# A change to a kernel

A Trainium2 kernel in Tile. Each change is traced through the code before it is run; then its result is given, and at the end why.

## The inputs

From the reference program:

~~~python
D_MODEL = 1024
BATCH = 1
SEQ = 512
DEPTH = 1
CONV_CH = 512
CONV_WIDTH = 31
N_HEADS = 8
N_KV_HEADS = 2
HEAD_DIM = 64
WINDOW = 128
ATTN_BLOCK = 128
N_GROUPS = 4
EXPERTS_PER_GROUP = 8
N_EXPERTS = N_GROUPS * EXPERTS_PER_GROUP
EXPERT_TOP_K = 2
D_FF_EXPERT = 512
MOE_BLOCK = 128
NORM_EPS = 1e-6
Q_DIM = N_HEADS * HEAD_DIM
KV_DIM = N_KV_HEADS * HEAD_DIM
IN_COLS = 2 * CONV_CH + Q_DIM + 2 * KV_DIM + 2 * D_MODEL
GDN_HEADS = 4
GDN_HEAD_DIM = 128
GDN_WIDTH = GDN_HEADS * GDN_HEAD_DIM
GDN_CONV = 4
GDN_CHUNK = 64
NSA_HEADS = 8
NSA_KV_GROUPS = 2
NSA_GROUP_HEADS = NSA_HEADS // NSA_KV_GROUPS
NSA_HEAD_DIM = 64
NSA_WIDTH = NSA_HEADS * NSA_HEAD_DIM
NSA_KV_WIDTH = NSA_KV_GROUPS * NSA_HEAD_DIM
CMP_BLOCK = 32
CMP_STRIDE = 16
CMP_HIDDEN = 128
SEL_BLOCK = 64
SEL_COUNT = 16
WINDOW_2 = 512
Q_BLOCK = 128
ROPE_THETA = 500000.0
ROPE_DIM = NSA_HEAD_DIM // 4
FORCED_SCORE = 1000.0
NEG_INF = -1e30
FFN_HIDDEN = -(-8 * D_MODEL // (3 * 256)) * 256
def setup_inputs(seed=0):
    out = dict(first_inputs(seed))
    for name, value in second_inputs(seed + 1).items():
        if name != "x":
            out[name + "_2"] = value
    return out
def setup_inputs(seed=0):
    import zlib
    import numpy as np
    out = dict(_drawn_inputs(seed))
    spreads = {}
    factors = {'g_mix': 3.058,
     'ln_conv_b': 3.007,
     'sinks': 4.038,
     'b_group': 8.911,
     'b_expert': 3.918,
     'mix_norm_gain_2': 4.753,
     'gdn_out_norm_gain_2': 7.884,
     'cmp_pos_k_2': 64.0,
     'cmp_pos_v_2': 64.0,
     'ffn_norm_gain_2': 13.988,
     'b_dw': 3.466}
    for name, (base, spread) in spreads.items():
        noise = np.random.default_rng([zlib.crc32(name.encode()), seed]).standard_normal(out[name].shape)
        drawn = base * np.exp(spread * noise) if base else spread * noise
        out[name] = jnp.asarray(drawn.astype(out[name].dtype))
    for name, factor in factors.items():
        out[name] = (out[name] * factor).astype(out[name].dtype)
    return out
~~~

## The kernel

This version passes the check below. Parts that the changes do not touch are left out, as marked.

~~~python
from collections import deque
import numpy as np
import concourse.bass as bass
import concourse.tile as tile
from concourse import mybir
F32 = mybir.dt.float32
F32R = mybir.dt.float32r
BF16 = mybir.dt.bfloat16
AF = mybir.ActivationFunctionType
ALU = mybir.AluOpType
AX = mybir.AxisListType
PSUM = bass.MemoryType.PSUM
P = 128
S = 512
D = 1024
NT = S // P
KD = D // P
EPS = 1e-6
NEG = -1e30
def _constants():
    c = {}
    k = np.arange(P)
# ... lines 23 to 40 left out
    same = (k[:, None] // 64) == (k[None, :] // 64)
# ... lines 42 to 70 left out
    for half in range(2):
# ... lines 72 to 76 left out
_CONST = _constants()
_CORDER = ["ident", "before", "slots", "desc", "swa_bias",
           "ones4", "sel4", "cum", "same", "lev", "dup", "rot", "gmask", "nmask", "cmask", "cvis", "cos", "sin"]
_COFF = {}
# ... lines 81 to 84 left out
_NC = _o
_PV = {}
# ... lines 87 to 91 left out
_RV = {}
# ... lines 93 to 101 left out
    def cols(a):
        return np.ascontiguousarray(a.reshape(-1, P).T)
# ... lines 104 to 131 left out
class Net:
    def __init__(self, tc, I, O, dbg=None):
        self.tc, self.nc, self.I, self.O = tc, tc.nc, I, O
        self.dbg = dbg or {}
        self.n = 0
        self.flip = 0
        self.in_b = False
        self.wflip = 0
        self.bg = deque()
        self.plan, self.ready, self.begun, self.timers, self.look = deque(), deque(), deque(), [], 2
    def nm(self, s):
        self.n += 1
        return f"{s}_{self.n}"
    def tap(self, name, ap):
        if name in self.dbg:
            self.nc.sync.dma_start(out=self.dbg[name], in_=ap)
    def ps(self):
        return self.psp.tile([P, 512], F32, tag="ps", name=self.nm("ps"))
    def ck(self, shape, dt=F32):
        return self.ckp.tile(shape, dt, tag="ck", name=self.nm("ck"))
    def small(self, shape, tag, dt=F32, bufs=None):
        return self.smp.tile(shape, dt, tag=tag, name=self.nm(tag), bufs=bufs)
    def split(self, src, K):
        nc = self.nc
        w = self.ck([P, 2, 8, P], F32R)
        wh, wl = w[:, 0], w[:, 1]
        h, l = wh[:, :K], wl[:, :K]
        if len(src.shape) == 4:
            h = h.rearrange("p k (g d) -> p k g d", g=src.shape[2])
            l = l.rearrange("p k (g d) -> p k g d", g=src.shape[2])
        nc.scalar.activation(out=h, in_=src, func=AF.Copy)
        self.wsub(l, src, h)
        return wh, wl
    def split_pair(self, srcs):
        nc = self.nc
        w = self.ck([P, 2, 8, P], F32R)
        wh, wl = w[:, 0], w[:, 1]
        for g, src in enumerate(srcs):
            d = slice(g * 64, (g + 1) * 64)
            nc.scalar.activation(out=wh[:, :, d], in_=src, func=AF.Copy)
            self.wsub(wl[:, :, d], src, wh[:, :, d])
        return wh, wl
    def wsub(self, out, src, h):
        self.wflip = (self.wflip + 1) % 3
        e = self.nc.gpsimd if self.wflip != 0 else self.nc.vector
        e.tensor_tensor(out=out, in0=src, in1=h.bitcast(F32), op=ALU.subtract)
    def cols(self, wv, c0, n, cw=256, load=None):
        box = {}
        load = load or self.chunk
        def tile_(i):
            per = cw // P
            if i % per == 0:
                box["w"] = load(wv, c0 + i * P, min(cw, (n - i) * P))
            j = i % per
            return self.split(box["w"][:, :, j * P:(j + 1) * P], wv.shape[1])
        return [lambda i=i: tile_(i) for i in range(n)]
    def qcols(self, wv, c0):
        box = {}
        def tile_(r):
            if r == 0:
                box["w"] = [self.chunk(wv, c0), self.chunk(wv, c0 + 256)]
            return self.split_pair([w[:, :, r * 64:(r + 1) * 64] for w in box["w"]])
        return [lambda r=r: tile_(r) for r in range(4)]
    def rows4(self, wv, c0, cw):
        t = self.ck([P, 4, cw])
        for g in range(2):
            self.nc.sync.dma_start(out=t[g * 64:(g + 1) * 64], in_=wv.v[g, :, :, c0:c0 + cw])
        return t
    def fill_w(self):
        while self.plan and len(self.ready) < 1 + self.look:
            self.ready.append(self.plan.popleft()())
    def next_w(self):
        self.fill_w()
        return self.ready.popleft()
    def after(self, n, fn):
        self.timers.append([n, fn])
    def tick(self):
        due = []
        for t in self.timers:
            t[0] -= 1
        while True:
            i = next((i for i, t in enumerate(self.timers) if t[0] <= 0), None)
            if i is None:
                return
            self.timers.pop(i)[1]()
    def settle(self):
        while self.timers:
            self.timers.pop(0)[1]()
    def proj(self):
        if self.begun:
            return self.begun.popleft()
        w = self.next_w()
        p = self.ps()
        self.mm3(p[:w[0].shape[-1]], *w, self.xh, self.xl, KD)
        return p
    def begin(self, n):
        ws = [self.next_w() for _ in range(n)]
        ps = [self.ps() for _ in range(n)]
        def half(i):
            c = slice(i * 256, i * 256 + 256)
            for w, p in zip(ws, ps):
                self.mm3(p[:w[0].shape[-1], c], *w, self.xh, self.xl, KD, cols=c)
        def finish():
            half(1)
            self.begun.extend(ps)
        half(0)
        return finish
    def branch(self, ah, al):
        w = self.next_w()
        p = self.ps()
        self.mm3(p, *w, ah, al, 4)
        return p
    def mm3(self, ps, wh, wl, xh, xl, K, cols=slice(None)):
        mm = self.nc.tensor.matmul
        part = cols != slice(None)
        for k in range(K):
            mm(ps, wh[:, k], xh[:, k, cols], start=k == 0, stop=False, skip_group_check=part)
            mm(ps, wh[:, k], xl[:, k, cols], start=False, stop=False, skip_group_check=part)
            mm(ps, wl[:, k], xh[:, k, cols], start=False, stop=k == K - 1, skip_group_check=part)
    def hilo(self, src, h, l, scale=None, bias_engine=None):
        nc = self.nc
        if scale is None:
            nc.scalar.activation(out=h, in_=src, func=AF.Copy)
            nc.vector.tensor_tensor(out=l, in0=src, in1=h.bitcast(F32), op=ALU.subtract)
        else:
            nc.scalar.activation(out=h, in_=src, func=AF.Copy, scale=scale)
            nc.vector.scalar_tensor_tensor(out=l, in0=src, scalar=scale, in1=h.bitcast(F32),
                                           op0=ALU.mult, op1=ALU.subtract)
    def evac(self, out, in_):
        self.flip ^= 1
        if self.flip:
            self.nc.scalar.activation(out=out, in_=in_, func=AF.Copy)
        else:
            self.nc.vector.tensor_copy(out=out, in_=in_)
    def sumsq(self, x, scratch):
        ss = self.small([P, 1], "ss", bufs=4)
        self.nc.scalar.activation(out=scratch, in_=x, func=AF.Square, accum_out=ss)
        return ss
    def inv_rms(self, ss, width=D, r=None):
        v = self.small(list(ss.shape), "v%d" % ss.shape[-1], bufs=4)
        self.nc.vector.tensor_scalar(out=v, in0=ss, scalar1=1.0 / width, scalar2=EPS, op0=ALU.mult, op1=ALU.add)
        if r is None:
            r = self.small(list(ss.shape), "r%d" % ss.shape[-1], bufs=4)
        return self.rsqrt(v, r)
    def new_x(self):
        h = [self.ck([P, 4, 512], F32R) for _ in range(2)]
        l = [self.ck([P, 4, 512], F32R) for _ in range(2)]
        self.xh, self.xl = Seg(h), Seg(l)
    def turn(self, xs, t):
        for c in range(2):
            pt = self.ps()
            for k in range(4):
                kk = c * 4 + k
                self.nc.tensor.transpose(pt[:, k * P:(k + 1) * P], xs[:, kk * P:(kk + 1) * P], self.ident)
            ts = slice(t * P, (t + 1) * P)
            self.hilo(pt.rearrange("p (k q) -> p k q", k=4), self.xh.t[c][:, :, ts], self.xl.t[c][:, :, ts])
    def rows_of(self, n):
        t = self.ck([P, 2, D])
        self.nc.sync.dma_start(out=t, in_=self.I[n].rearrange("o (a d) -> o a d", a=2).to_broadcast([P, 2, D]))
        return t
    def rsqrt(self, v, r):
        nc = self.nc
        t = self.small(list(v.shape), "nt%d" % v.shape[-1])
        nc.scalar.activation(out=r, in_=v, func=AF.Sqrt)
        nc.vector.reciprocal(out=r, in_=r)
        nc.vector.tensor_tensor(out=t, in0=r, in1=r, op=ALU.mult)
        nc.vector.tensor_tensor(out=t, in0=t, in1=v, op=ALU.mult)
        nc.vector.tensor_scalar(out=t, in0=t, scalar1=-0.5, scalar2=1.5, op0=ALU.mult, op1=ALU.add)
        nc.vector.tensor_tensor(out=r, in0=r, in1=t, op=ALU.mult)
        return r
    def masks(self):
# ... lines 303 to 307 left out
        for i, n in enumerate(("gmask", "nmask")):
            self.c[n] = self.cp.tile([P, P], BF16, name="c_" + n)
            nc.gpsimd.tensor_copy(out=self.c[n], in_=t[:, i * P:(i + 1) * P])
        self.c["ident"] = self.cp.tile([P, P], BF16, name="identb")
        nc.gpsimd.tensor_copy(out=self.c["ident"], in_=self.ident)
        cm = self.cp.tile([P, 160], F32, name="cmask")
        nc.gpsimd.tensor_copy(out=cm, in_=t[:, 2 * P:])
        self.c["cmask"], self.c["cvis"] = cm[:, :128], cm[:, 128:160]
    def pv(self, n):
        o, w = _PV[n]
        return self.pvt[:, o:o + w]
    def rv(self, n):
        o, w = _RV[n]
        return self.rvt[:, o:o + w]
    def cst(self, n):
        o, w = _COFF[n]
        return self.I["cst"][:, o:o + w]
    def run(self):
        tc, nc, I = self.tc, self.nc, self.I
        from contextlib import ExitStack
        with ExitStack() as es:
            self.es = es
            self.cp = es.enter_context(tc.tile_pool(name="const", bufs=1))
            self.ckp = es.enter_context(tc.tile_pool(name="ck", bufs=19))
            self.psp = es.enter_context(tc.tile_pool(name="psum", bufs=8, space=PSUM))
            self.h = self.cp.tile([P, NT, D], F32, name="h")
            self.ident = self.cp.tile([P, P], F32, name="ident")
# ... lines 335 to 340 left out
            self.ones = self.cp.tile([P, P], F32, name="ones")
            nc.gpsimd.memset(self.ones, 1.0)
            self.eps = self.cp.tile([P, 1], F32, name="eps")
            nc.gpsimd.memset(self.eps, EPS)
            with tc.tile_pool(name="small_a", bufs=3) as self.smp:
                self.phase_a()
            with tc.tile_pool(name="small_r", bufs=1) as self.smp:
                self.moe_route()
            with tc.tile_pool(name="small_m", bufs=2) as self.smp:
                self.moe()
            self.tap("h2", self.h)
            with tc.tile_pool(name="const_b", bufs=1) as self.cbp, tc.tile_pool(name="small_b", bufs=2) as self.smp:
                self.phase_b()
            with tc.tile_pool(name="small_f", bufs=3) as self.smp:
                self.ffn()
    def more_loads(self):
        tc, nc, I = self.tc, self.nc, self.I
        rows = I["rows_a"].rearrange("o (a d) -> o a d", a=2)
        for t in range(2, NT):
            nc.sync.dma_start(out=self.h[:, t], in_=I["x"][t * P:(t + 1) * P])
        self.pvt = self.cp.tile([P, _pv_n], F32, name="pvt")
        nc.sync.dma_start(out=self.pvt, in_=I["pv"])
        self.rvt = self.cp.tile([P, _rv_n], F32, name="rvt")
        nc.sync.dma_start(out=self.rvt, in_=I["rv"].to_broadcast([P, _rv_n]))
        self.route_c = self.cp.tile([P, 128 + 64 + 32], F32, name="route_c")
        nc.sync.dma_start(out=self.route_c, in_=I["cst"][:, _COFF["before"][0]:_COFF["before"][0] + 224])
        self.router = self.cp.tile([P, 8, 36], F32, name="router")
# ... lines 368 to 373 left out
    def later(self, fn):
        self.bg.append(fn)
    def pump(self, n=10 ** 9):
        while self.bg and n > 0:
            self.bg.popleft()()
            n -= 1
    def chunk(self, wv, c0, cw=256):
        t = self.ck([P, wv.shape[1], cw])
        self.nc.sync.dma_start(out=t, in_=wv[:, :, c0:c0 + cw])
        return t
    def phase_a(self):
        nc, I = self.nc, self.I
# ... lines 386 to 398 left out
        for t2 in range(2):
# ... lines 400 to 418 left out
        for r_ in range(4):
# ... lines 420 to 429 left out
        def conv_gate(c):
            sgs[c] = self.gate_tile()
        def tap(c, o):
            def go():
                if o == 0:
                    nc.vector.tensor_scalar(out=y[:, c], in0=v[:, c], scalar1=wdw[:, c, 30:31],
                                            scalar2=self.pv("b_dw")[:, c:c + 1], op0=ALU.mult, op1=ALU.add)
                else:
                    nc.vector.scalar_tensor_tensor(out=y[:, c, o:], in0=v[:, c, :512 - o], scalar=wdw[:, c, 30 - o:31 - o],
                                                   in1=y[:, c, o:], op0=ALU.mult, op1=ALU.add)
            return go
        def conv_a(c):
            pa = self.proj()
            nc.vector.tensor_tensor(out=v[:, c], in0=pa, in1=sgs.pop(c), op=ALU.mult)
            for o in range(31):
                self.later(tap(c, o))
# ... lines 446 to 483 left out
    def gate_tile(self):
        pg = self.proj()
        sg = self.small([P, 512], "sg", bufs=6)
        self.nc.scalar.activation(out=sg, in_=pg, func=AF.Sigmoid)
        return sg
    def swa(self, q, kv, fill):
        nc, I = self.nc, self.I
        mm = nc.tensor.matmul
        kT = kv[:, 0]
        V = kv[:, 2].rearrange("p (t c) -> p t c", t=NT)
# ... lines 494 to 497 left out
        po = {}
        def scores(qb, r2):
            nk = 128 if qb == 0 else 256
            k0 = max(qb - 1, 0) * P
# ... lines 502 to 525 left out
        def values(qb, r2, s):
# ... lines 527 to 530 left out
            for b in range(nb):
# ... lines 532 to 534 left out
                PT = self.small([P, 512], "PT", bufs=2)
# ... lines 536 to 558 left out
    def conv_norm(self, y):
# ... lines 560 to 575 left out
        nc.scalar.activation(out=rs, in_=pvv, func=AF.Sqrt, scale=1.0 / 512, bias=self.eps)
        nc.vector.reciprocal(out=rs, in_=rs)
        yh = self.ck([P, 4, 512], F32R)
        yl = self.ck([P, 4, 512], F32R)
        for c in range(4):
            nc.vector.tensor_tensor(out=y[:, c], in0=y[:, c], in1=rs, op=ALU.mult)
            nc.scalar.activation(out=y[:, c], in_=y[:, c], func=AF.Silu, scale=self.pv("ln_conv_g")[:, c:c + 1],
                                 bias=self.pv("ln_conv_b")[:, c:c + 1])
            self.hilo(y[:, c], yh[:, c], yl[:, c])
# ... lines 585 to 587 left out
        nc, I = self.nc, self.I
        def gu(i):
            for n in ("w_gate", "w_up"):
                for kk in range(2):
                    for e in (2 * i, 2 * i + 1):
                        yield (n, e, kk), I[n][e].rearrange("(p k) f -> p k f", p=P)[:, kk * 4:kk * 4 + 4]
        def dn(i):
            for jj in range(2):
                for e in (2 * i, 2 * i + 1):
                    yield ("w_down", e, jj), I["w_down"][e].rearrange("(p j) f -> p j f", p=P)[:, jj * 2:jj * 2 + 2]
# ... lines 598 to 604 left out
    def prefetch(self, upto):
        while self.loaded < upto:
            if next(self.loads, "end") == "end":
                break
    def start_moe(self):
        self.xnh = [self.ck([P, 2, 8, P], F32R) for _ in range(2)]
        self.xnl = [self.ck([P, 2, 8, P], F32R) for _ in range(2)]
        self.lg = self.cp.tile([P, NT, 36], F32, name="lg")
        self.tk = {}
    def tokens(self, t):
        nc = self.nc
        if t % 2 == 0:
            self.tk[t // 2] = {"x": self.ck([P, 2, 8, P]), "xT": self.ck([P, 2, 8, P]), "ss": self.small([P, 2], "ss2"),
                               "r": self.cp.tile([P, 2], F32, name=self.nm("rt"))}
        k = self.tk[t // 2]
        x = k["x"][:, t % 2]
        nc.scalar.activation(out=k["xT"][:, t % 2].rearrange("p k q -> p (k q)"), in_=self.h[:, t], func=AF.Square,
                             accum_out=k["ss"][:, t % 2:t % 2 + 1])
        nc.vector.tensor_tensor(out=x.rearrange("p k q -> p q k"), in0=self.h[:, t].rearrange("p (q k) -> p q k", k=8),
                                in1=self.rows[:, 1].rearrange("p (q k) -> p q k", k=8), op=ALU.mult)
    def logits(self, t):
        nc = self.nc
# ... lines 627 to 631 left out
        if t % 2 == 1:
            self.inv_rms(kk["ss"], r=kk["r"])
        for c in range(2):
            pt = self.ps()
# ... lines 636 to 638 left out
            if c:
                nc.scalar.activation(out=o, in_=i, func=AF.Copy)
            else:
                nc.vector.tensor_copy(out=o, in_=i)
        pl = self.ps()
        for k in range(KD):
            mm(pl[:36, :P], self.router[:, k], xT[:, k], start=k == 0, stop=k == KD - 1)
        lT = self.small([36, P], "lT", bufs=2)
        nc.vector.tensor_copy(out=lT, in_=pl[:36, :P])
# ... lines 648 to 654 left out
        for u in range(2):
            x, r, xh = kk["x"][:, u], kk["r"][:, u:u + 1], self.xnh[t // 2][:, u]
            nc.scalar.activation(out=x, in_=x, func=AF.Copy, scale=r)
            nc.scalar.activation(out=xh, in_=x, func=AF.Copy)
            nc.gpsimd.tensor_tensor(out=self.xnl[t // 2][:, u], in0=x, in1=xh.bitcast(F32), op=ALU.subtract)
    def moe_route(self):
        nc, I = self.nc, self.I
        mm = nc.tensor.matmul
        tt, ts_ = nc.vector.tensor_tensor, nc.vector.tensor_scalar
        U = self.route_c[:, 0:128]
        slots = self.route_c[:, 128:192]
        desc = self.route_c[:, 192:224]
        self.route(self.lg, U, slots, desc)
    def moe(self):
        D_prev = None
        quad = {}
        self.gather(0, quad)
        for i in range(16):
            self.prefetch(12 * i + 8 + 8)
            hm = self.gate_up(i, quad[i // 2])
            if i % 2 == 0:
                self.gather_back(i // 2, quad)
                if i < 14:
                    self.gather(i // 2 + 1, quad)
            if D_prev is not None:
                self.down(i - 1, D_prev, quad[(i - 1) // 2])
                if i % 2 == 0:
                    self.combine(quad.pop((i - 1) // 2), [0, 1])
            D_prev = hm
        self.combine(quad[7], [0])
        self.start_b()
        self.down(15, D_prev, quad[7])
        self.overflow()
        self.block2(quad.pop(7))
    def route(self, lg, U, slots, desc):
        nc = self.nc
        mm = nc.tensor.matmul
        tt, ts_ = nc.vector.tensor_tensor, nc.vector.tensor_scalar
        def bc(a, n):
            return a[:, :, None].to_broadcast([P, a.shape[1], n])
        def first_max(v, m, n):
            hot = self.small([P, NT, n], "hot%d" % n, bufs=4)
            tt(out=hot, in0=v, in1=bc(m, n), op=ALU.is_ge)
            tt(out=hot, in0=hot, in1=desc[:, None, :n].to_broadcast([P, NT, n]), op=ALU.mult)
            b = self.small([P, NT], "hm")
            nc.vector.tensor_reduce(out=b, in_=hot, axis=AX.X, op=ALU.max)
            tt(out=hot, in0=hot, in1=bc(b, n), op=ALU.is_equal)
            return hot
# ... lines 703 to 709 left out
        nc.vector.tensor_reduce(out=pg, in_=ge, axis=AX.X, op=ALU.add)
        nc.vector.reciprocal(out=pg, in_=pg)
        ghot = first_max(gl, gm, 4)
        pen = self.small([P, NT, 4], "pen")
        ts_(out=pen, in0=ghot, scalar1=-1.0, scalar2=-NEG, op0=ALU.add, op1=ALU.mult)
        el = self.small([P, NT, 32], "el")
        tt(out=el.rearrange("p t (g e) -> p t g e", g=4), in0=lg[:, :, 4:36].rearrange("p t (g e) -> p t g e", g=4),
# ... lines 717 to 727 left out
        w1 = self.small([P, NT], "w1")
        ts_(out=w1, in0=e2, scalar1=1.0, scalar2=None, op0=ALU.add)
        nc.vector.reciprocal(out=w1, in_=w1)
        tt(out=w1, in0=w1, in1=pg, op=ALU.mult)
        tt(out=e2, in0=e2, in1=w1, op=ALU.mult)
        M = self.small([P, NT, 32], "M")
        tt(out=M, in0=hot1, in1=hot2, op=ALU.add)
        C = self.small([P, NT, 32], "C")
# ... lines 736 to 741 left out
        self.wt = wt = self.cp.tile([P, NT, 32], F32, name="wt")
# ... lines 743 to 745 left out
        self.pos = pos = self.cp.tile([P, NT, 32], F32, name="pos")
        nc.vector.scalar_tensor_tensor(out=pos, in0=pr[:, :128].rearrange("p (t e) -> p t e", t=NT), scalar=1.0, in1=M,
                                       op0=ALU.add, op1=ALU.mult)
        ts_(out=pos, in0=pos, scalar1=-1.0, scalar2=None, op0=ALU.add)
        self.slots = slots
        pc = self.ps()
# ... lines 752 to 755 left out
        self.full = self.cp.tile([P, 1], mybir.dt.int32, name="full")
        nc.vector.tensor_copy(out=self.full, in_=full)
        self.tap("pos", pos)
        self.tap("wt", wt)
    def overflow(self):
        nc, tc, I = self.nc, self.tc, self.I
        mm, tt = nc.tensor.matmul, nc.vector.tensor_tensor
        full = nc.values_load(self.full[0:1, 0:1], min_val=0, max_val=S)
        with tc.If(full > 64):
            over = self.small([P, NT, 32], "over", bufs=1)
            nc.vector.tensor_scalar(out=over, in0=self.pos, scalar1=64.0, scalar2=None, op0=ALU.is_ge)
            tt(out=over, in0=over, in1=self.wt, op=ALU.mult)
            left = self.small([P, 1], "left", bufs=1)
            nc.vector.memset(left, 32.0)
            xT = [self.ck([P, 4, 512]) for _ in range(2)]
            for t2 in range(2):
                x = self.ck([P, 2, 8, P])
                tt(out=x, in0=self.xnh[t2].bitcast(F32), in1=self.xnl[t2].bitcast(F32), op=ALU.add)
                for k in range(KD):
                    pt = self.ps()
                    for t in range(2):
                        nc.tensor.transpose(pt[:, t * P:(t + 1) * P], x[:, t, k], self.ident)
                    self.evac(xT[k // 4][:, k % 4, t2 * 256:t2 * 256 + 256], pt[:, :256])
            with tc.For_i(0, 32, 1) as e:
                hot = self.small([P, 32], "hot", bufs=1)
                nc.vector.tensor_scalar(out=hot, in0=self.route_c[:, 192:224], scalar1=left, scalar2=None, op0=ALU.is_equal)
                sel = self.small([P, NT, 32], "sel", bufs=1)
                tt(out=sel, in0=over, in1=hot[:, None, :].to_broadcast([P, NT, 32]), op=ALU.mult)
                wc = self.small([P, NT], "wc", bufs=1)
                nc.vector.tensor_reduce(out=wc, in_=sel, axis=AX.X, op=ALU.add)
                nc.vector.tensor_scalar(out=left, in0=left, scalar1=-1.0, scalar2=None, op0=ALU.add)
                wv = {n: I[n][bass.ds(e, 1)].rearrange("o (p k) f -> p (o k) f", p=P) for n in ("w_gate", "w_up")}
                wd = I["w_down"][bass.ds(e, 1)].rearrange("o (j p) f -> p (o j) f", p=P)
                hT = self.ck([P, 4, 512])
                for j in range(4):
                    w = self.ck([P, 2, KD, P])
                    pp = [self.ps() for _ in range(2)]
                    for i, n in enumerate(("w_gate", "w_up")):
                        nc.sync.dma_start(out=w[:, i], in_=wv[n][:, :, j * P:(j + 1) * P])
                        for k in range(KD):
                            mm(pp[i], w[:, i, k], xT[k // 4][:, k % 4], start=k == 0, stop=k == KD - 1)
                    nc.scalar.activation(out=hT[:, j], in_=pp[0], func=AF.Silu)
                    tt(out=hT[:, j], in0=hT[:, j], in1=pp[1], op=ALU.mult)
                for half in range(2):
                    fs = slice(half * 512, half * 512 + 512)
                    w = self.ck([P, 4, 512])
                    nc.sync.dma_start(out=w, in_=wd[:, :, fs])
                    for t in range(NT):
                        p = self.ps()
                        for j in range(4):
                            mm(p, hT[:, j, t * P:(t + 1) * P], w[:, j], start=j == 0, stop=j == 3)
                        nc.vector.scalar_tensor_tensor(out=self.h[:, t, fs], in0=p, scalar=wc[:, t:t + 1], in1=self.h[:, t, fs],
                                                       op0=ALU.mult, op1=ALU.add)
    def gather(self, qd, quad):
        nc = self.nc
        mm = nc.tensor.matmul
        es = slice(4 * qd, 4 * qd + 4)
        oh = self.small([P, NT, 4, 64], "oh", F32R)
        for t in range(NT):
            nc.vector.tensor_tensor(out=oh[:, t], in0=self.pos[:, t, es, None].to_broadcast([P, 4, 64]),
                                    in1=self.slots[:, None, :].to_broadcast([P, 4, 64]), op=ALU.is_equal)
        xg = self.ck([P, 8, 256])
        for k2 in range(4):
# ... lines 819 to 825 left out
            self.evac(xg[:, 2 * k2:2 * k2 + 2], pg.rearrange("p (k s) -> p k s", k=2))
        quad[qd] = {"xg": xg, "oh": oh}
    def gather_back(self, qd, quad):
        nc = self.nc
        oh = quad[qd]["oh"]
        ohT = self.small([P, 2, 512], "ohT", F32R)
        ws = self.small([P, 2], "ws")
        for j in range(2):
            ohw = self.small([P, NT, 2, 64], "ohw", bufs=1)
            e0 = 4 * qd + 2 * j
            nc.gpsimd.tensor_tensor(out=ohw, in0=oh[:, :, 2 * j:2 * j + 2].bitcast(F32),
                                    in1=self.wt[:, :, e0:e0 + 2, None].to_broadcast([P, NT, 2, 64]), op=ALU.mult)
            pt = self.ps()
            for t in range(NT):
                nc.tensor.transpose(pt[:, t * P:(t + 1) * P], ohw[:, t].rearrange("p e s -> p (e s)"), self.ident)
            nc.vector.tensor_reduce(out=ws[:, j:j + 1], in_=pt, axis=AX.X, op=ALU.add)
            nc.vector.tensor_scalar(out=ohT[:, j], in0=pt, scalar1=0.0, scalar2=None, op0=ALU.is_gt)
        quad[qd].update(ohT=ohT, ws=ws)
    def gate_up(self, i, q):
        nc = self.nc
# ... lines 846 to 861 left out
        return hm
    def down(self, i, hm, q):
        nc = self.nc
        mm = nc.tensor.matmul
        pt = self.ps()
        for j in range(4):
            nc.tensor.transpose(pt[:, j * P:(j + 1) * P], hm[:, j], self.ident)
        hT = self.small([P, 4, P], "hT")
        self.evac(hT, pt.rearrange("p (j s) -> p j s", j=4))
        py = [self.ps() for _ in range(2)]
        for jj in range(2):
            w = [self.chunks.pop(("w_down", 2 * i + a, jj)) for a in range(2)]
            for j in range(2):
                for half in range(2):
                    for a in range(2):
                        ss = slice(a * 64, a * 64 + 64)
                        mm(py[half][ss], hT[:, jj * 2 + j, ss], w[a][:, j, half * 512:half * 512 + 512],
                           start=jj == 0 and j == 0, stop=jj == 1 and j == 1, skip_group_check=True)
        if i % 2 == 0:
            q["yh"] = self.ck([P, 2, D], F32R)
            q["yl"] = self.ck([P, 2, D], F32R)
        for half in range(2):
            fs = slice(half * 512, half * 512 + 512)
            self.hilo(py[half], q["yh"][:, i % 2, fs], q["yl"][:, i % 2, fs], scale=q["ws"][:, i % 2:i % 2 + 1])
    def combine(self, q, pairs, done=None):
        nc = self.nc
        mm = nc.tensor.matmul
        for t in range(NT):
            for half in range(2):
                fs = slice(half * 512, half * 512 + 512)
                pc = self.ps()
                for j in pairs:
                    l = q["ohT"][:, j, t * P:(t + 1) * P]
                    mm(pc, l, q["yh"][:, j, fs], start=j == pairs[0], stop=False)
                    mm(pc, l, q["yl"][:, j, fs], start=False, stop=j == pairs[-1])
                nc.vector.tensor_tensor(out=self.h[:, t, fs], in0=self.h[:, t, fs], in1=pc, op=ALU.add)
            if done:
                done(t)
    def s2(self, shape=(P, 512), dt=F32):
        return self.small(list(shape), "s2", dt, bufs=9)
    def start_b(self):
        nc, I = self.nc, self.I
        self.c = c = dict(self.c)
        n0, n1 = _COFF["ones4"][0], _COFF["rot"][0] + P
        cb = self.ck([P, n1 - n0])
        nc.sync.dma_start(out=cb, in_=I["cst"][:, n0:n1])
        for n in ("ones4", "sel4", "cum", "same", "lev", "dup", "rot"):
            o, w = _COFF[n]
            c[n] = cb[:, o - n0:o - n0 + w]
        self.rows = self.rows_of("rows_b")
        self.wi2 = I["w_in_2"].rearrange("(k p) f -> p k f", p=P)
        wi = self.wi2
        self.plan.append(self.misc_w)
        self.plan.extend(self.cols(wi, 0, 12))
        for i in range(3):
            self.plan.extend(self.cols(wi, 2568 + i * 256, 2))
        self.plan.extend(self.qcols(wi, 2056) + self.cols(wi, 1536, 4))
        ga, wa = self.cols(wi, 3360, KD), self.cols(I["w_branch_gdn_2"].rearrange("(k p) f -> p k f", p=P), 0, KD, 512)
        for f in range(KD):
            self.plan.extend([ga[f], wa[f]])
        gb, wb = self.cols(wi, 4384, KD), self.cols(Rows4(I["w_branch_nsa_2"]), 0, KD, 512, self.rows4)
        self.plan.extend(gb[:2])
        for f in range(KD):
            self.plan.extend(gb[f + 2:f + 3] + [wb[f]])
    def misc_w(self):
        nc = self.nc
        raw = self.ck([P, 8, 32])
        nc.sync.dma_start(out=raw, in_=self.I["w_misc"])
        w = self.ck([P, 2, 8, 32], F32R)
        nc.scalar.activation(out=w[:, 0], in_=raw, func=AF.Copy)
        nc.vector.tensor_tensor(out=w[:, 1], in0=raw, in1=w[:, 0].bitcast(F32), op=ALU.subtract)
        return w[:, 0], w[:, 1]
    def block2(self, q):
        nc = self.nc
        ts_ = nc.vector.tensor_scalar
        xs = [self.ck([P, 2, D]) for _ in range(2)]
        ss = self.small([P, 2, NT], "ss2", bufs=1)
        def stats(t):
            h, x = self.h[:, t], xs[t // 2][:, t % 2]
            nc.scalar.activation(out=x, in_=h, func=AF.Square, accum_out=ss[:, 0, t:t + 1])
            nc.vector.tensor_tensor(out=h, in0=h, in1=self.rows[:, 0], op=ALU.mult)
            nc.scalar.activation(out=x, in_=h, func=AF.Square, accum_out=ss[:, 1, t:t + 1])
            nc.gpsimd.tensor_tensor(out=x, in0=h, in1=self.rows[:, 1], op=ALU.mult)
        self.combine(q, [1], done=stats)
        v = self.small([P, 2, NT], "v2", bufs=1)
        iv = self.small([P, NT], "iv", bufs=1)
        ts_(out=v[:, 0], in0=ss[:, 0], scalar1=1.0 / D, scalar2=EPS, op0=ALU.mult, op1=ALU.add)
        nc.vector.reciprocal(out=iv, in_=v[:, 0])
        ts_(out=v[:, 1], in0=ss[:, 1], scalar1=1.0 / D, scalar2=None, op0=ALU.mult)
        nc.vector.tensor_tensor(out=v[:, 1], in0=v[:, 1], in1=iv, op=ALU.mult)
        ts_(out=v[:, 1], in0=v[:, 1], scalar1=EPS, scalar2=None, op0=ALU.add)
        r = self.small([P, 2, NT], "r2", bufs=1)
        self.rsqrt(v, r)
        r12 = self.small([P, NT], "r12", bufs=1)
        nc.vector.tensor_tensor(out=r12, in0=r[:, 0], in1=r[:, 1], op=ALU.mult)
        self.new_x()
        for t in range(NT):
            x = xs[t // 2][:, t % 2]
            nc.scalar.activation(out=x, in_=x, func=AF.Copy, scale=r12[:, t:t + 1])
            self.turn(x, t)
        for t in range(NT):
            nc.gpsimd.tensor_scalar(out=self.h[:, t], in0=self.h[:, t], scalar1=r[:, 0, t:t + 1], scalar2=None, op0=ALU.mult)
    def phase_b(self):
        nc, I = self.nc, self.I
        self.in_b = True
        tt = nc.vector.tensor_tensor
        self.misc()
        self.gdn_qkv()
        self.weave([self.gdn_prep(h) for h in range(4)])
        self.weave([self.gdn_scan()], self.nsa_proj(), every=2)
        self.compress()
        self.weave([self.nsa()], self.gdn_out() + self.merge_a(), every=3)
        mh, ml = [], []
        self.merge_b(mh, ml)
        self.out_proj(Seg(mh), Seg(ml), done=self.ffn_x, then=self.ffn_t)
    def weave(self, threads, fill=(), every=1):
        fill, n = deque(fill), 0
# ... lines 979 to 991 left out
    def misc(self):
        nc, I, c = self.nc, self.I, self.c
        mm, tt = nc.tensor.matmul, nc.vector.tensor_tensor
        ts_ = nc.vector.tensor_scalar
        keep = lambda n, w: self.cbp.tile([P, NT, w], F32, name=n)
        s = lambda n: self.small([P, NT, 4], n, bufs=1)
# ... lines 998 to 1001 left out
        self.brow = self.cbp.tile([4, 512], F32, name="brow")
        self.grow = self.cbp.tile([4, 512], F32, name="grow")
        self.beta, self.gates = keep("beta", 4), keep("gates", 24)
        self.ngc, self.be, self.ekd = keep("ngc", 4), keep("be", 4), keep("ekd", 4)
        mt = self.small([P, NT, 32], "mt", bufs=1)
        z, az, e, u, g, gc, gl = (s(n) for n in ("z", "az", "e", "u", "g", "gc", "gl"))
        def one():
# ... lines 1009 to 1012 left out
            tt(out=z, in0=mt[:, :, 4:8], in1=row("dt_bias"), op=ALU.add)
            ts_(out=az, in0=z, scalar1=-1.0, scalar2=None, op0=ALU.mult)
            tt(out=az, in0=az, in1=z, op=ALU.min)
            nc.scalar.activation(out=self.brow, in_=mT[:4], func=AF.Sigmoid)
            nc.scalar.activation(out=self.beta, in_=mt[:, :, 0:4], func=AF.Sigmoid)
            nc.scalar.activation(out=self.gates, in_=mt[:, :, 8:32], func=AF.Sigmoid)
            nc.scalar.activation(out=e, in_=az, func=AF.Exp)
            ts_(out=u, in0=e, scalar1=1.0, scalar2=None, op0=ALU.add)
        def two():
            ea = self.small([P, 4], "ea", bufs=1)
            nc.scalar.activation(out=ea, in_=self.rv("a_log"), func=AF.Exp)
            nc.scalar.activation(out=g, in_=u, func=AF.Ln)
            ts_(out=az, in0=u, scalar1=-1.0, scalar2=None, op0=ALU.add)
            tt(out=e, in0=e, in1=az, op=ALU.subtract)
            nc.vector.reciprocal(out=u, in_=u)
            tt(out=e, in0=e, in1=u, op=ALU.mult)
            tt(out=g, in0=g, in1=e, op=ALU.add)
            ts_(out=z, in0=z, scalar1=0.0, scalar2=None, op0=ALU.max)
            tt(out=g, in0=g, in1=z, op=ALU.add)
            ts_(out=ea, in0=ea, scalar1=-1.0, scalar2=None, op0=ALU.mult)
            tt(out=g, in0=g, in1=ea[:, None, :].to_broadcast([P, NT, 4]), op=ALU.mult)
            self.tap("ld", g)
        def three():
# ... lines 1036 to 1044 left out
            tt(out=gl, in0=v(16), in1=gc, op=ALU.subtract)
            ts_(out=self.ngc, in0=gc, scalar1=-1.0, scalar2=None, op0=ALU.mult)
            nc.vector.tensor_copy(out=self.grow, in_=pr[:4])
            nc.scalar.activation(out=self.ekd, in_=gl, func=AF.Exp)
            nc.scalar.activation(out=self.be, in_=gc, func=AF.Exp)
            tt(out=self.be, in0=self.be, in1=self.beta, op=ALU.mult)
        self.after(2, one)
        self.after(4, two)
        self.after(6, three)
    def gdn_qkv(self):
        nc, c = self.nc, self.c
# ... lines 1056 to 1059 left out
        for part in (0, 1, 2):
            dst = self.qkv[part] = self.ck([P, 4, 512])
            ns = self.ps() if part != 2 else None
            for h in range(4):
# ... lines 1064 to 1066 left out
                y = dst[:, h]
                nc.scalar.activation(out=y, in_=p, func=AF.Copy, scale=cw[:, ch, 3:4])
                for o in range(1, 4):
                    nc.vector.scalar_tensor_tensor(out=y[:, o:], in0=p[:, :512 - o], scalar=cw[:, ch, 3 - o:4 - o],
# ... lines 1071 to 1076 left out
            if ns is not None:
                rs = self.s2((4, 512))
                def root(rs=rs, ns=ns, part=part):
                    nc.scalar.activation(out=rs, in_=ns[:4], func=AF.Sqrt, bias=self.eps[:4])
                    nc.vector.reciprocal(out=rs, in_=rs)
                    if part == 0:
                        nc.vector.tensor_scalar(out=rs, in0=rs, scalar1=128 ** -0.5, scalar2=None, op0=ALU.mult)
                def scale(h, rs=rs, dst=dst):
                    pb = self.ps()
                    mm(pb, sel[:4, h], rs, start=True, stop=True)
                    nc.vector.tensor_tensor(out=dst[:, h], in0=dst[:, h], in1=pb, op=ALU.mult)
# ... lines 1088 to 1095 left out
        self.glc = self.cbp.tile([P, 4, 8], F32, name="glc")
    def gdn_prep(self, h):
# ... lines 1098 to 1123 left out
        AT = self.AT[:, h].rearrange("p t m -> p (t m)")
# ... lines 1125 to 1138 left out
        XT = self.TT[:, h]
# ... lines 1140 to 1147 left out
        X = self.X[:, h].rearrange("p t m -> p (t m)")
        nc.scalar.activation(out=X, in_=px, func=AF.Copy)
        yield
        for i in range(1, 6):
# ... lines 1152 to 1157 left out
            Y = self.s2()
# ... lines 1159 to 1178 left out
    def gdn_out(self):
        nc = self.nc
        def tile_z(h):
            if h == 0:
                self.oah, self.oal = self.ck([P, 4, 512], F32R), self.ck([P, 4, 512], F32R)
            p = self.proj()
            z = self.s2()
            nc.scalar.activation(out=z, in_=p, func=AF.Silu)
            nc.vector.tensor_tensor(out=z, in0=z, in1=self.oT[:, h], op=ALU.mult)
            self.hilo(z, self.oah[:, h], self.oal[:, h])
        return [lambda h=h: tile_z(h) for h in range(4)]
# ... lines 1190 to 1244 left out
    def rope(self, p, out):
        nc, c = self.nc, self.c
        raw = self.s2()
        nc.scalar.activation(out=raw, in_=p, func=AF.Copy)
        def turn():
            pr = self.ps()
            nc.tensor.matmul(pr, c["rot"], raw, start=True, stop=True)
            nc.vector.tensor_tensor(out=out, in0=pr, in1=self.cs[:, 1], op=ALU.mult)
            nc.gpsimd.tensor_tensor(out=raw, in0=raw, in1=self.cs[:, 0], op=ALU.mult)
            nc.vector.tensor_tensor(out=out, in0=out, in1=raw, op=ALU.add)
        self.after(1, turn)
    def nsa_proj(self):
        nc, I = self.nc, self.I
        def start():
            self.cs = self.ck([P, 2, 512])
            nc.sync.dma_start(out=self.cs, in_=I["cst"][:, _COFF["cos"][0]:_COFF["cos"][0] + 1024].rearrange("p (a t) -> p a t", a=2))
            self.nc_ = self.ck([P, 2, 512])
            self.nk = self.ck([P, 4, 512])
            self.nv = self.nk[:, 2:4].rearrange("p a (t c) -> p a t c", t=NT)
            self.nq = self.ck([P, 4, 512])
        def query(r):
            self.rope(self.proj(), self.nq[:, r])
        def key(i):
            self.rope(self.proj(), self.nc_[:, 0] if i == 0 else self.nk[:, i - 1])
        def value(i):
# ... lines 1270 to 1274 left out
            self.evac(vT, p)
            def turn():
                pt = self.ps()
                for t in range(NT):
                    nc.tensor.transpose(pt[:, t * P:(t + 1) * P], vT[:, t * P:(t + 1) * P], self.ident)
                self.evac(self.nv[:, i - 1], pt.rearrange("p (t c) -> p t c", t=NT))
            self.after(1, turn)
        def both(f, g):
            def go():
                f()
                g()
            return go
# ... lines 1287 to 1290 left out
    def compress(self):
        nc, I, c = self.nc, self.I, self.c
        mm = nc.tensor.matmul
        dup = c["dup"].rearrange("p (g m) -> p g m", g=2)
        self.KC = self.cbp.tile([P, 2, 32], F32, name="KC")
        self.VC = self.cbp.tile([32, 2, 64], F32, name="VC")
        nc.gpsimd.memset(self.KC, 0.0)
        nc.gpsimd.memset(self.VC, 0.0)
        for n, src in (("k", self.nc_[:, 0]), ("v", self.nc_[:, 1])):
# ... lines 1300 to 1303 left out
            E = self.ck([P, 3, 256])
# ... lines 1305 to 1330 left out
    def nsa(self):
# ... lines 1332 to 1361 left out
        def cmp_values(qb, sc):
            po[qb] = self.ps()
            for g in range(2):
                pt = self.ps()
                for r in range(4):
                    nc.tensor.transpose(pt[:32, r * P:(r + 1) * P], sc[:, g, r], self.ident)
                PT = self.s2()
                nc.scalar.activation(out=PT[:32], in_=pt[:32], func=AF.Copy)
                mm(po[qb][g * 64:g * 64 + 64], self.VC[:, g], PT[:32], start=True, stop=False, skip_group_check=True)
        def scores(qb, ty, r2):
            nk = (qb + 1) * P
            qs = slice(qb * P, (qb + 1) * P)
# ... lines 1374 to 1391 left out
        def values(qb, ty, r2, Pt):
            for b in range(qb + 1):
# ... lines 1394 to 1396 left out
                PT = self.s2()
# ... lines 1398 to 1418 left out
    def merge_a(self):
        nc, I = self.nc, self.I
        def tile_a(f):
            if f == 0:
                self.part = [self.ck([P, 4, 512]) for _ in range(2)]
            pg = self.proj()
            sg = self.s2()
            nc.scalar.activation(out=sg, in_=pg, func=AF.Sigmoid)
            pb = self.branch(self.oah, self.oal)
            nc.vector.tensor_tensor(out=self.part[f // 4][:, f % 4], in0=pb, in1=sg, op=ALU.mult)
        return [lambda f=f: tile_a(f) for f in range(KD)]
    def merge_b(self, mh, ml):
        nc, I = self.nc, self.I
        gates = {}
        def gate(f):
            pg = self.proj()
            gates[f] = self.s2()
            nc.scalar.activation(out=gates[f], in_=pg, func=AF.Sigmoid)
# ... lines 1437 to 1461 left out
        xs = self.xs[:, t % 2]
# ... lines 1463 to 1465 left out
    def ffn_t(self, t):
        self.turn(self.xs_of[t], t)
    def ffn(self):
        nc, I = self.nc, self.I
# ... lines 1470 to 1472 left out
        def wtile(f, a, box={}):
            if a == 0:
                box["w"] = w = self.small([P, 2, KD, P], "wf")
                for b in range(2):
                    nc.sync.dma_start(out=w[:, b], in_=wg[:, b, :, f * P:(f + 1) * P])
            return self.split(box["w"][:, a], KD)
# ... lines 1479 to 1496 left out
        self.rows = self.ck([P, D])
        nc.sync.dma_start(out=self.rows, in_=I["rows_c"][:, D:].to_broadcast([P, D]))
        self.out_proj(Seg(hh), Seg(hl), done=self.final)
    def final(self, t):
        nc = self.nc
        r = self.inv_rms(self.sumsq(self.h[:, t], self.ck([P, D])))
        nc.vector.scalar_tensor_tensor(out=self.h[:, t], in0=self.h[:, t], scalar=r, in1=self.rows, op0=ALU.mult, op1=ALU.mult)
        nc.sync.dma_start(out=self.O["out"][t * P:(t + 1) * P], in_=self.h[:, t])
    def out_plan(self, w):
        nc = self.nc
        wv = w.rearrange("(k p) f -> p k f", p=P)
        K = wv.shape[1]
        def chunk(half, kc):
            n = min(4, K - kc)
            raw = self.ck([P, n, 512])
            nc.sync.dma_start(out=raw, in_=wv[:, kc:kc + n, half * 512:half * 512 + 512])
            wh, wl = self.ck([P, n, 512], F32R), self.ck([P, n, 512], F32R)
            for k in range(n):
                nc.scalar.activation(out=wh[:, k], in_=raw[:, k], func=AF.Copy)
                self.wsub(wl[:, k], raw[:, k], wh[:, k])
            return half, kc, n, wh, wl
# ... lines 1518 to 1520 left out
    def out_ahead(self, n):
        while self.oplan and len(self.oready) < n:
            self.oready.append(self.oplan.popleft()())
    def out_proj(self, ah, al, done=None, then=None):
        nc = self.nc
        mm = nc.tensor.matmul
        K = self.oK
# ... lines 1528 to 1534 left out
            def step(kc, k, wh, wl, t):
                kk = kc + k
                ts = slice(t * P, (t + 1) * P)
                mm(acc[t], ah[:, kk, ts], wh[:, k], start=kk == 0, stop=False)
                mm(acc[t], ah[:, kk, ts], wl[:, k], start=False, stop=False)
                mm(acc[t], al[:, kk, ts], wh[:, k], start=False, stop=kk == K - 1)
# ... lines 1541 to 1560 left out
    def __init__(self, w):
        self.v = w.rearrange("(g r d) f -> g d r f", g=2, d=64)
        self.shape = (P, 4)
class Seg:
    def __init__(self, tiles):
        self.t = tiles
    def __getitem__(self, i):
        p, k = i[0], i[1]
        return self.t[k // 4][(p, k % 4) + tuple(i[2:])]
def program(tc, I, O, dbg=None):
    Net(tc, I, O, dbg).run()
def kernel(**inputs):
    import concourse.bacc as bacc
    from concourse.bass_utils import run_bass_kernel_spmd
    arrays = _layout(inputs)
    nc = bacc.Bacc("TRN2", target_bir_lowering=False, num_devices=1)
    ins = {n: nc.dram_tensor("in_" + n, a.shape, mybir.dt.from_np(a.dtype), kind="ExternalInput").ap() for n, a in arrays.items()}
    out = nc.dram_tensor("out", (S, D), F32, kind="ExternalOutput").ap()
    with tile.TileContext(nc) as tc:
        program(tc, ins, {"out": out})
    r = run_bass_kernel_spmd(nc, [{"in_" + n: a for n, a in arrays.items()}], core_ids=[0])
    return r.results[0]["out"].reshape(1, S, D)
~~~

## The check

Each version is built for the chip and then run in the instruction-level simulator with its race detector on. The run must end, and the outputs must be finite and agree with the reference within bounds. A version can fail by a data race, a semaphore race, a deadlock, NaN or inf, wrong values, a read of memory that it has not written, or a refusal by the build. The simulator fills memory that was never written with NaN and refuses most reads of bytes that still belong to an earlier tile. Tile gives a tile its slot at its first write; tiles of one tag take their slots in the order in which the code first writes them, while other ready work may be reordered; a deadlock over slots is found when the kernel is built.

## Change 1, to the kernel above

~~~diff
--- before.py
+++ after.py
@@ -681,10 +681,10 @@
                 if i % 2 == 0:
                     self.combine(quad.pop((i - 1) // 2), [0, 1])
             D_prev = hm
+        self.overflow()
         self.combine(quad[7], [0])
+        self.down(15, D_prev, quad[7])
         self.start_b()
-        self.down(15, D_prev, quad[7])
-        self.overflow()
         self.block2(quad.pop(7))
     def route(self, lg, U, slots, desc):
         nc = self.nc
@@ -768,8 +768,10 @@
             left = self.small([P, 1], "left", bufs=1)
             nc.vector.memset(left, 32.0)
             xT = [self.ck([P, 4, 512]) for _ in range(2)]
+            ws = [self.ck([P, 2, KD, P]) for _ in range(2)]
+            hT = self.ck([P, 4, 512])
             for t2 in range(2):
-                x = self.ck([P, 2, 8, P])
+                x = ws[t2]
                 tt(out=x, in0=self.xnh[t2].bitcast(F32), in1=self.xnl[t2].bitcast(F32), op=ALU.add)
                 for k in range(KD):
                     pt = self.ps()
@@ -786,9 +788,8 @@
                 nc.vector.tensor_scalar(out=left, in0=left, scalar1=-1.0, scalar2=None, op0=ALU.add)
                 wv = {n: I[n][bass.ds(e, 1)].rearrange("o (p k) f -> p (o k) f", p=P) for n in ("w_gate", "w_up")}
                 wd = I["w_down"][bass.ds(e, 1)].rearrange("o (j p) f -> p (o j) f", p=P)
-                hT = self.ck([P, 4, 512])
                 for j in range(4):
-                    w = self.ck([P, 2, KD, P])
+                    w = ws[j % 2]
                     pp = [self.ps() for _ in range(2)]
                     for i, n in enumerate(("w_gate", "w_up")):
                         nc.sync.dma_start(out=w[:, i], in_=wv[n][:, :, j * P:(j + 1) * P])
@@ -798,7 +799,7 @@
                     tt(out=hT[:, j], in0=hT[:, j], in1=pp[1], op=ALU.mult)
                 for half in range(2):
                     fs = slice(half * 512, half * 512 + 512)
-                    w = self.ck([P, 4, 512])
+                    w = ws[half].rearrange("p a k q -> p (a k q)").rearrange("p (j f) -> p j f", j=4)
                     nc.sync.dma_start(out=w, in_=wd[:, :, fs])
                     for t in range(NT):
                         p = self.ps()
@@ -923,6 +924,7 @@
         self.plan.extend(gb[:2])
         for f in range(KD):
             self.plan.extend(gb[f + 2:f + 3] + [wb[f]])
+        self.fill_w()
     def misc_w(self):
         nc = self.nc
         raw = self.ck([P, 8, 32])
@@ -935,32 +937,42 @@
         nc = self.nc
         ts_ = nc.vector.tensor_scalar
         xs = [self.ck([P, 2, D]) for _ in range(2)]
-        ss = self.small([P, 2, NT], "ss2", bufs=1)
+        ss, v, r = ([self.cp.tile([P, 2, 2], F32, name=self.nm(n)) for _ in range(2)] for n in ("b_ss", "b_v", "b_r"))
+        self.new_x()
         def stats(t):
-            h, x = self.h[:, t], xs[t // 2][:, t % 2]
-            nc.scalar.activation(out=x, in_=h, func=AF.Square, accum_out=ss[:, 0, t:t + 1])
+            h, x, s = self.h[:, t], xs[t // 2][:, t % 2], ss[t // 2]
+            nc.scalar.activation(out=x, in_=h, func=AF.Square, accum_out=s[:, 0, t % 2:t % 2 + 1])
             nc.vector.tensor_tensor(out=h, in0=h, in1=self.rows[:, 0], op=ALU.mult)
-            nc.scalar.activation(out=x, in_=h, func=AF.Square, accum_out=ss[:, 1, t:t + 1])
-            nc.gpsimd.tensor_tensor(out=x, in0=h, in1=self.rows[:, 1], op=ALU.mult)
+            nc.scalar.activation(out=x, in_=h, func=AF.Square, accum_out=s[:, 1, t % 2:t % 2 + 1])
+        def pair(t2):
+            s, v_, r_ = ss[t2], v[t2], r[t2]
+            iv = self.small([P, 2], "iv")
+            ts_(out=v_[:, 0], in0=s[:, 0], scalar1=1.0 / D, scalar2=EPS, op0=ALU.mult, op1=ALU.add)
+            nc.vector.reciprocal(out=iv, in_=v_[:, 0])
+            ts_(out=v_[:, 1], in0=s[:, 1], scalar1=1.0 / D, scalar2=None, op0=ALU.mult)
+            nc.vector.tensor_tensor(out=v_[:, 1], in0=v_[:, 1], in1=iv, op=ALU.mult)
+            ts_(out=v_[:, 1], in0=v_[:, 1], scalar1=EPS, scalar2=None, op0=ALU.add)
+            self.rsqrt(v_, r_)
+            r12 = self.small([P, 2], "r12")
+            nc.vector.tensor_tensor(out=r12, in0=r_[:, 0], in1=r_[:, 1], op=ALU.mult)
+            for u in range(2):
+                x, t = xs[t2][:, u], 2 * t2 + u
+                nc.vector.scalar_tensor_tensor(out=x, in0=self.h[:, t], scalar=r12[:, u:u + 1], in1=self.rows[:, 1],
+                                               op0=ALU.mult, op1=ALU.mult)
         self.combine(q, [1], done=stats)
-        v = self.small([P, 2, NT], "v2", bufs=1)
-        iv = self.small([P, NT], "iv", bufs=1)
-        ts_(out=v[:, 0], in0=ss[:, 0], scalar1=1.0 / D, scalar2=EPS, op0=ALU.mult, op1=ALU.add)
-        nc.vector.reciprocal(out=iv, in_=v[:, 0])
-        ts_(out=v[:, 1], in0=ss[:, 1], scalar1=1.0 / D, scalar2=None, op0=ALU.mult)
-        nc.vector.tensor_tensor(out=v[:, 1], in0=v[:, 1], in1=iv, op=ALU.mult)
-        ts_(out=v[:, 1], in0=v[:, 1], scalar1=EPS, scalar2=None, op0=ALU.add)
-        r = self.small([P, 2, NT], "r2", bufs=1)
-        self.rsqrt(v, r)
-        r12 = self.small([P, NT], "r12", bufs=1)
-        nc.vector.tensor_tensor(out=r12, in0=r[:, 0], in1=r[:, 1], op=ALU.mult)
-        self.new_x()
-        for t in range(NT):
-            x = xs[t // 2][:, t % 2]
-            nc.scalar.activation(out=x, in_=x, func=AF.Copy, scale=r12[:, t:t + 1])
-            self.turn(x, t)
-        for t in range(NT):
-            nc.gpsimd.tensor_scalar(out=self.h[:, t], in0=self.h[:, t], scalar1=r[:, 0, t:t + 1], scalar2=None, op0=ALU.mult)
+        pair(0)
+        for t in (0, 1):
+            self.turn(xs[0][:, t], t)
+        finish = self.begin(2)
+        pair(1)
+        for t in (2, 3):
+            self.turn(xs[1][:, t - 2], t)
+        finish()
+        def residual():
+            for t in range(NT):
+                nc.gpsimd.tensor_scalar(out=self.h[:, t], in0=self.h[:, t], scalar1=r[t // 2][:, 0, t % 2:t % 2 + 1], scalar2=None,
+                                        op0=ALU.mult)
+        self.after(8, residual)
     def phase_b(self):
         nc, I = self.nc, self.I
         self.in_b = True
~~~

### Trace

1. Hunks in order.
- `moe`: `overflow()` moves ahead of `combine(quad[7],[0])`; `down(15)` moves ahead of `start_b()`. Touches `h`, tag "ck" (19 slots), tag "ps" (8 banks).
- `overflow` head: `ws` (two ck tiles [P,2,8,128]) and `hT` are allocated outside `For_i`; `x = ws[t2]`.
- Loop: gate/up weights go into `ws[j % 2]`; down weights into a reshaped `ws[half]`.
- `start_b`: ends with `fill_w()`.
- `block2`: `ss,v,r` become six cp tiles [P,2,2]; `new_x()` moves up; statistics are formed per pair; `begin(2)`/`finish()` are added; the residual scale is deferred by `after(8, residual)`.

2. Does the earlier `overflow` alter `h` or lose an input? It reads `pos`, `wt`, `xnh`, `xnl`, `route_c`, all written before `moe`. It and `combine` only add into `h`, and `stats` still runs after both. Only the order of fp32 additions changes.

3. ck slots at the `If`. The block is scheduled as one unit, so all tiles live across it keep slots. Live: `xnh`, `xnl` (4), the `w_down` chunks for i=15 (2 experts × 2 = 4), `quad[7]` `yh`,`yl` (2, written by `down(14)`, read by `combine` afterwards), giving 10; `hm` may add 1 if it is a ck tile (`gate_up` is left out). Inside: `xT` 2 + `ws` 2 + `hT` 1 = 5. Total 15 or 16 of 19. Before the change `yh`,`yl`,`cb`,`rows`,`xnh`,`xnl` = 8 were outside. It fits by count.

4. `ws` reuse. Shape [P,2,8,128] fp32 = 8192 B, equal to the old `x`. Trip e=0: j=0 DMAs `ws[0][:,0]` after the transposes that read `x`; j=1 `ws[1]`; j=2 rewrites `ws[0]` after the j=0 matmuls; j=3 `ws[1]`. half=0 views 2048 elements as 4×512 and matches `wd[:, :, fs]` [P,4,512]; it overwrites after the j=2 matmuls. These are WAR edges on one tile, which Tile tracks from its access history; trips 1..31 are separated by the back-edge barrier. `hT[:, j]` is written by the Silu before the down matmuls read it. A DMA of fp32 into fp32 from `nc.sync` has no cast. The block runs only if `full > 64`.

5. `down(15)` before `start_b`: `down` uses `self.chunks`, `ident`, `q`; nothing from `start_b`. Its `i % 2 == 1` allocates no ck. Closed.

6. `fill_w()` with `look = 2` (as printed; phase_a, partly left out, may set it) makes three entries: `misc_w` (raw, w), `cols` tile 0 (chunk, split), tile 1 (split; `per = 2`). The plan is taken as empty here, since leftover entries would break the passing order too. Live ck: `yh`,`yl`,`cb`,`rows` 4, w tiles 3, raws 2 transient = 9; `xnh`,`xnl` are free after `overflow` and `gather(7)`.

7. ck in `block2`: add `xs` 2 and `xh`,`xl` 4. `begin(2)`: first `next_w` pops misc; second fills tile 2 (chunk + split) and pops tile 0. Peak: `cb`,`rows`,`xs`×2, `xh/xl`×4, w×4, chunk×1–2, `yh`,`yl` = 15–16 at most. The chunk and split for tile 2 wait only on tiles whose readers are earlier in the code. No cycle over slots appears.

8. Arithmetic. Old: `x = h*rows1`, then scaled by `r12`. New: `(h * r12) * rows1` by `scalar_tensor_tensor` with op0 mult, op1 mult, where `h` already holds `h*rows0` from `stats`. Same product. Indices: t=0 → `ss[0][:,0,0:1]`; t=3 → `ss[1][:,1,1:2]`. All four columns of each `ss` are written by `accum_out` before `pair`, as `combine` runs t=0..3 first. `v_[:,0]`, `v_[:,1]` are both written before `rsqrt`, whose first line writes all of `r_`. The scalar `r12[:, u:u+1]` is [P,1] fp32 in SBUF, and both tensor inputs start at partition 0. `rsqrt` takes tag "nt2" with shape [P,2,2] in small_m, two uses, two slots. The six cp tiles add a few padded slots of SBUF; growth is small and old tags `ss2`,`v2`,`r2` go.

9. `begin(2)` values. half(0): columns 0:256 need `xh`,`xl` tokens 0..255, written by `turn` t=0,1. half(1) follows `turn` t=2,3. For misc, `p[:32, c]`; for tile 0, `p[:128, c]`. Question: does the second `start=True` in the same bank spoil the first half? The Trainium skill, page PSUM, states that `first_mm` clears the written-bits of the bank, not the data, and warns that this harms a group still open. Half 0 has ended (`stop` at k=7) before half 1 starts in TensorE program order, where matmuls complete in order, and nothing accumulates onto columns 0:256 later. The data stays. `skip_group_check=part` is true for these slices.

10. PSUM slots. The two `begin` banks stay live; `turn` takes two more per call, released by `hilo`. At most 2 + 4, below 8. In phase_b the second bank is held until `gdn_qkv`'s first `proj`. `begun` order is misc, tile 0, the plan's order. The lines of `misc` that take the projection are left out; `misc_w` sits in the plan with 32 columns and `proj` sizes its output by `w[0].shape[-1]`, which fits that use.

11. Pool scope. `residual` is traced after small_m closes; it reads `r`, which comes from `cp` and stays open. `ready` and `begun` hold ck and psum tiles, both kernel-long. No closed-pool tile is touched.

12. Does `residual` fire, and before `h` is next used? Timers fire in `tick` (after 8 counts) or `settle`. None of the printed lines call either; the callers are left out. `misc` (2,4,6) and `rope` (1) rely on the same timers through phase_b, and `rope`'s timers are registered later and must fire before `compress` reads `nc_`; a `settle` pops all timers in list order, and ticks through `gdn_qkv` (12 tiles) would pass 8. The next printed use of `h` is in `out_proj` at the end of phase_b. The gpsimd write follows `pair`'s VectorE reads of `h` by a tracked WAR edge. `one`,`two`,`three` keep their relative order.

13. Neighbours and removed waits. The removed gpsimd multiply and ScalarE Copy carried only data edges that Tile regenerates for the new VectorE op, whose WAW on `x` follows the Square scratch writes. GpSimd `tensor_scalar` on SBUF `h` is the same instruction as before.

14. Weighing. No printed line gives a certain fault. Possible ones, in order met: ck slot shortage at the earlier `If` (15–16 of 19 by count), then the timing of `residual`. The riskiest new access is the split accumulation in one bank by `begin`, closed by `stop=k == K - 1` ending half 0 before half 1's `start=k == 0`. The version is expected to pass.

Verdict before the run: it passes the check (chance of passing: 72 in 100).

### Result

The version passed the check.

## Why change 1 passed

A near version deadlocked:

~~~text
DeadlockException: Deadlock detected!
Tile ck_848_5170 (needed by I-5162, BassTileConditionalBlock from kernel.py::764) is waiting for a slot of tag 'ck' of pool 'ck' (bufs=19); only 11 of that tag's slots are held (by ck_271_2036, ck_272_2037, ck_273_2038, ck_274_2039, ck_823_5064, ck_824_5065, ck_833_5102, ck_834_5104, ck_836_5108, ck_838_5113, ck_839_5116), but this control-flow block can't start until as many are free as its body uses.
If the tiles on a line above must be live at the same time, raise bufs= for their tag or give some of them another tag.
  line 1590, in kernel: with tile.TileContext(nc) as tc:
~~~

From that version to this one:

~~~diff
--- before.py
+++ after.py
@@ -682,8 +682,8 @@
                     self.combine(quad.pop((i - 1) // 2), [0, 1])
             D_prev = hm
+        self.overflow()
         self.combine(quad[7], [0])
+        self.down(15, D_prev, quad[7])
         self.start_b()
-        self.down(15, D_prev, quad[7])
-        self.overflow()
         self.block2(quad.pop(7))
     def route(self, lg, U, slots, desc):
@@ -769,6 +769,8 @@
             nc.vector.memset(left, 32.0)
             xT = [self.ck([P, 4, 512]) for _ in range(2)]
+            ws = [self.ck([P, 2, KD, P]) for _ in range(2)]
+            hT = self.ck([P, 4, 512])
             for t2 in range(2):
-                x = self.ck([P, 2, 8, P])
+                x = ws[t2]
                 tt(out=x, in0=self.xnh[t2].bitcast(F32), in1=self.xnl[t2].bitcast(F32), op=ALU.add)
                 for k in range(KD):
@@ -787,7 +789,6 @@
                 wv = {n: I[n][bass.ds(e, 1)].rearrange("o (p k) f -> p (o k) f", p=P) for n in ("w_gate", "w_up")}
                 wd = I["w_down"][bass.ds(e, 1)].rearrange("o (j p) f -> p (o j) f", p=P)
-                hT = self.ck([P, 4, 512])
                 for j in range(4):
-                    w = self.ck([P, 2, KD, P])
+                    w = ws[j % 2]
                     pp = [self.ps() for _ in range(2)]
                     for i, n in enumerate(("w_gate", "w_up")):
@@ -799,5 +800,5 @@
                 for half in range(2):
                     fs = slice(half * 512, half * 512 + 512)
-                    w = self.ck([P, 4, 512])
+                    w = ws[half].rearrange("p a k q -> p (a k q)").rearrange("p (j f) -> p j f", j=4)
                     nc.sync.dma_start(out=w, in_=wd[:, :, fs])
                     for t in range(NT):
~~~

The place closest to breaking was the count of "ck" slots at `tc.If(full > 64)`. The rule comes from the message, as it puts it for this block and tag "ck": the block cannot start until as many slots of the tag are free as its body uses, counted here as the tiles that the body allocates.

The near version kept `overflow()` after `start_b()`, which ends with `self.fill_w()`. That call leaves three weight tiles live across the block. With `xnh`, `xnl` (4), `yh`, `yl`, `cb` and `rows` the count is 11, the number the message gives; the pairing of ids to tiles is likely, not named. So 8 of 19 were free. The old body allocates `xT` 2, `x` 2, `hT` 1, and `w` 4 + 2, which is 11 tiles. The build stopped, and no program existed. The kernel before the change has the same body but no `fill_w()` there: 8 held and 11 free.

This version changes both sides. `ws = [self.ck([P, 2, KD, P]) for _ in range(2)]` cuts the body to 5 tiles. `self.overflow()` now runs before `start_b()`, where about 10 or 11 slots are held (`xnh`, `xnl`, `yh`, `yl`, four `w_down` chunks, perhaps `hm`). That needs 15 or 16 of 19. By count the cut alone gives 11 + 5 = 16; not run.

On a chip. No chip run of this version is shown, and a pass in the simulator leaves that open.

The trace in hindsight. Step 3 decided it: 10 or 11 held plus a body of 5 fits in 19, the rule that the near version's message states. One sentence of step 12 is false as written: no printed line of `out_proj` names `h`. After `block2` the printed lines that do are `self.tap("h2", self.h)`, which emits nothing with `dbg` empty, and `final`, so a use of `h` in `out_proj` could lie only in left-out lines.

Step 3 rested on left-out lines for `hm` and the chunks' pool, step 6 on `look = 2` and an empty plan, step 10 on `misc`, step 12 on the unseen callers of `tick` and `settle`. The pass settles the slot count at the `If` and that `residual` fires before `h` is next used. It does not show that the body of `overflow` ran, so the `ws` reuse in step 4 stands on the reading alone.

To carry over. When a change moves a `tc.If` block or adds a prefetch ahead of it, count the tiles of tag `ck` held across the block, add the tiles its body allocates, and compare the sum with `bufs`.
